# A change to a kernel

A Trainium2 kernel in Tile. Each change is traced through the code before it is run; then its result is given, and at the end why.

## The inputs

From the reference program:

~~~python
D_MODEL = 1024
BATCH = 1
SEQ = 256
DEPTH = 2
N_A_LAYERS = DEPTH // 2
N_B_LAYERS = DEPTH - N_A_LAYERS
N_DENSE_LAYERS = (DEPTH + 1) // 2
N_MOE_LAYERS = DEPTH // 2
SB_HEADS = 16
SB_HEAD_DIM = D_MODEL // SB_HEADS
DIFF_HEADS = 8
DIFF_HEAD_DIM = D_MODEL // (2 * DIFF_HEADS)
DIFF_V_DIM = 2 * DIFF_HEAD_DIM
LAMBDA_INIT_STD = 0.1
ROPE_THETA = 500000.0
ROPE_DIM = DIFF_HEAD_DIM // 4
D_FF_DENSE = 2816
N_EXPERTS = 8
TOP_K = 2
D_FF_EXPERT = 3584
BLOCK = 128
RMS_EPS = 1e-5
kernel_name = "yoco_stickbreaking_diffattn_moe_trunk"
_drawn_inputs = setup_inputs
def setup_inputs(seed: int = 0) -> dict:
    key = jax.random.key(seed)
    ks = jax.random.split(key, 24)
    f32 = jnp.float32
    D = D_MODEL
    def w(k, shape, fan_in):
        return jax.random.normal(k, shape, f32) * (fan_in ** -0.5)
    def gain(k, shape):
        return 1.0 + 0.02 * jax.random.normal(k, shape, f32)
    kv_width = 2 * DIFF_HEADS * DIFF_HEAD_DIM + DIFF_HEADS * DIFF_V_DIM
    return {
        "x": jax.random.normal(ks[0], (BATCH, SEQ, D), f32),
        "sb_norm_g": gain(ks[1], (N_A_LAYERS, D)),
        "sb_w_qkv": w(ks[2], (N_A_LAYERS, D, 3 * SB_HEADS * SB_HEAD_DIM), D),
        "sb_w_o": w(ks[3], (N_A_LAYERS, SB_HEADS * SB_HEAD_DIM, D), SB_HEADS * SB_HEAD_DIM),
        "kv_norm_g": gain(ks[4], (D,)),
        "diff_w_kv": w(ks[5], (D, kv_width), D),
        "diff_norm_g": gain(ks[6], (N_B_LAYERS, D)),
        "diff_w_q": w(ks[7], (N_B_LAYERS, D, 2 * DIFF_HEADS * DIFF_HEAD_DIM), D),
        "diff_lambda_q1": LAMBDA_INIT_STD * jax.random.normal(ks[8], (N_B_LAYERS, DIFF_HEAD_DIM), f32),
        "diff_lambda_k1": LAMBDA_INIT_STD * jax.random.normal(ks[9], (N_B_LAYERS, DIFF_HEAD_DIM), f32),
        "diff_lambda_q2": LAMBDA_INIT_STD * jax.random.normal(ks[10], (N_B_LAYERS, DIFF_HEAD_DIM), f32),
        "diff_lambda_k2": LAMBDA_INIT_STD * jax.random.normal(ks[11], (N_B_LAYERS, DIFF_HEAD_DIM), f32),
        "diff_subln_g": gain(ks[12], (N_B_LAYERS, DIFF_V_DIM)),
        "diff_w_o": w(ks[13], (N_B_LAYERS, DIFF_HEADS * DIFF_V_DIM, D), DIFF_HEADS * DIFF_V_DIM),
        "ffn_norm_g": gain(ks[14], (DEPTH, D)),
        "dense_w_gate_up": w(ks[15], (N_DENSE_LAYERS, D, 2 * D_FF_DENSE), D),
        "dense_w_down": w(ks[16], (N_DENSE_LAYERS, D_FF_DENSE, D), D_FF_DENSE),
        "moe_w_router": w(ks[17], (N_MOE_LAYERS, D, N_EXPERTS), D),
        "moe_w_gate_up": w(ks[18], (N_MOE_LAYERS, N_EXPERTS, D, 2 * D_FF_EXPERT), D),
        "moe_w_down": w(ks[19], (N_MOE_LAYERS, N_EXPERTS, D_FF_EXPERT, D), D_FF_EXPERT),
        "final_norm_g": gain(ks[20], (D,)),
    }
def setup_inputs(seed=0):
    import zlib
    import numpy as np
    out = dict(_drawn_inputs(seed))
    spreads = {}
    factors = {'diff_norm_g': 2.787,
     'diff_lambda_k1': 8.0,
     'diff_lambda_q2': 8.0,
     'final_norm_g': 8.721,
     'diff_subln_g': 3.769}
    for name, (base, spread) in spreads.items():
        noise = np.random.default_rng([zlib.crc32(name.encode()), seed]).standard_normal(out[name].shape)
        drawn = base * np.exp(spread * noise) if base else spread * noise
        out[name] = __import__('jax').numpy.asarray(drawn.astype(out[name].dtype))
    for name, factor in factors.items():
        out[name] = (out[name] * factor).astype(out[name].dtype)
    return out
~~~

## The kernel

This version passes the check below. Parts that the changes do not touch are left out, as marked.

~~~python
import math
from contextlib import ExitStack
import numpy as np
import concourse.bass as bass
import concourse.tile as tile
from concourse import mybir
from concourse._compat import with_exitstack
F32 = mybir.dt.float32
F32R = mybir.dt.float32r
I32 = mybir.dt.int32
AF = mybir.ActivationFunctionType
ALU = mybir.AluOpType
AX = mybir.AxisListType
PSUM = bass.MemoryType.PSUM
D = 1024
S = 256
FF = 2816
NE = 8
# ... lines 19 to 31 left out
def make_consts():
    c = np.zeros((128, N_CONST), np.float32)
    def put(name, a):
        lo, w = _COLS[name]
# ... lines 36 to 53 left out
class Clockwork:
    def __init__(self):
        self.now, self.n, self.due = 0, 0, []
    def later(self, steps, fn, *a):
        self.at(self.now + steps, fn, *a)
    def at(self, step, fn, *a):
        self.due.append((step, self.n, fn, a))
        self.n += 1
    def tick(self):
        self.now += 1
        ready = sorted(x[:2] + (k,) for k, x in enumerate(self.due) if x[0] <= self.now)
        for _, n, _ in ready:
            k = next(k for k, x in enumerate(self.due) if x[1] == n)
            _, _, fn, a = self.due.pop(k)
            fn(*a)
    def flush(self):
        while self.due:
            self.tick()
class Stream:
    def __init__(self, nc, raws, parts, items):
        self.nc, self.raws, self.parts, self.items = nc, raws, parts, items
        self.raw, self.split = {}, {}
# ... lines 76 to 82 left out
            t = self.raws.tile([128, ap.shape[1], ap.shape[2]], F32, name="raw")
# ... lines 84 to 86 left out
    def _split(self):
# ... lines 88 to 90 left out
        if by_column:
            b //= 2
            src = t[:, :, half * b:(half + 1) * b]
        else:
            a //= 2
            src = t[:, half * a:(half + 1) * a]
        hi = self.parts.tile([128, a, b], F32R, name="w_hi")
        lo = self.parts.tile([128, a, b], F32R, name="w_lo")
        self.nc.scalar.copy(hi, src)
        self.nc.vector.tensor_tensor(lo, src, hi.bitcast(F32), op=ALU.subtract)
# ... lines 101 to 111 left out
def trunk(ctx: ExitStack, tc: tile.TileContext, a, cst, out, dbg=None):
    nc = tc.nc
    dbg = dbg or {}
    ctx.enter_context(tc.manual_schedule())
    consts = ctx.enter_context(tc.tile_pool(name="consts", bufs=1))
    raws = ctx.enter_context(tc.tile_pool(name="raws", bufs=RAW_BUFS))
    parts = ctx.enter_context(tc.tile_pool(name="parts", bufs=SPLIT_BUFS))
    work = Clockwork()
    def up(w, col, width=512):
# ... lines 121 to 137 left out
    for part, g in ((0, 0), (1, 0), (0, 1), (1, 1), (2, 0), (2, 1)):
        items += up(wqkv, part * D + g * 512)
# ... lines 140 to 146 left out
    for g in range(2):
        items += up(wq, g * 512) + up(wkv, g * 512)
    for g in range(2):
        items += up(wkv, D + g * 512)
    items += o_loads(wo_b)
    def moe_items():
        r = []
        order = [(e, f) for e in range(NE) for f in range(0, FE, 512)]
        for k in range(len(order) + 1):
            if k < len(order):
                e, f = order[k]
                r += up(egu[e], f) + up(egu[e], FE + f)
            if k:
                e, f = order[k - 1]
                r += down(ed[e], f, 512, False)
        return r
    items += moe_items()
    h = consts.tile([128, 2, D], F32)
    C = consts.tile([128, N_CONST], F32)
# ... lines 166 to 177 stand in the diff
    def const(name):
        lo, w = _COLS[name]
        return C[:, lo:lo + w]
    ident = const("ident")
    nc.vector.memset(grow, 0.0)
    nc.vector.memset(grow0, 0.0)
# ... lines 184 to 190 stand in the diff
    W.start(1)
    nc.sync.dma_start(h[:, :, 512:], x_in[:, :, 512:])
    W.start(2)
# ... lines 194 to 199 stand in the diff
    nc.scalar.preload_act_table_set("natural_log_exp_and_others")
    nc.gpsimd.dma_start(wr, a["moe_w_router"][0].rearrange("(c p) e -> p c e", p=128))
    def late_consts():
        p = zt()
# ... lines 204 to 212 stand in the diff
        nc.vector.tensor_scalar(m[:, :n], ss, 1.0 / width, EPS, op0=ALU.mult, op1=ALU.add)
        nc.gpsimd.tensor_tensor(dst, m[:, :n], half_neg[:, :n], op=ALU.pow)
    def new_ss():
        return rms.tile([128, 2, 2], F32, name="ss")
    def squares(ss, n):
        for t in range(2):
            sq = rms.tile([128, 512], F32, name="sq", bufs=1)
            nc.scalar.activation(sq, h[:, t, n * 512:(n + 1) * 512], AF.Square, accum_out=ss[:, n, t:t + 1])
    def finish_scale(ss, r, rq=None):
        nc.vector.tensor_tensor(ss[:, 0], ss[:, 0], ss[:, 1], op=ALU.add)
        rsqrt(r, ss[:, 0], 2, D)
        if rq is not None:
            nc.vector.tensor_scalar(rq, r, 0.125, None, op0=ALU.mult)
    def new_r():
        return rms.tile([128, 2], F32, name="r"), rms.tile([128, 2], F32, name="rq")
    mm = ctx.enter_context(tc.tile_pool(name="mm", bufs=4, space=PSUM))
    zp = ctx.enter_context(tc.tile_pool(name="z", bufs=3, space=PSUM))
    op = ctx.enter_context(tc.tile_pool(name="o", bufs=1, space=PSUM))
    def zt():
        return zp.tile([128, 512], F32, name="z")
    def mt():
        return mm.tile([128, 512], F32, name="mm")
# ... lines 235 to 238 left out
    def split_t(ps, src, dsts, c0, scale):
        p = ps()
        pv = p.rearrange("p (c n) -> p c n", c=2)
        for c in range(2):
            for t in range(2):
                nc.tensor.transpose(pv[:, c, t * 128:(t + 1) * 128], src(t, c), ident)
        for hi, lo, g in dsts:
# ... lines 246 to 249 left out
            for c in range(2):
                col = gcol[:, g + scale * c:g + scale * c + 1]
# ... lines 252 to 262 left out
    def project(mm, xh, xl, width=512, nsub=4):
        ps = [mm.tile([128, 512], F32, name="mm") for _ in range(2)]
        a_n = 8 // nsub
        for s in range(nsub):
            wh, wl = W.next()
            for t in range(2):
                for k in range(a_n):
                    c = a_n * s + k
                    mm3(ps[t][:, :width], xh[:, c, t * 128:(t + 1) * 128], xl[:, c, t * 128:(t + 1) * 128],
                        wh[:, k], wl[:, k], c == 0, c == 7)
                work.tick()
        return ps
# ... lines 275 to 281 left out
    def transpose_later(dsts, half):
        for q in range(2):
            work.later(2 + q, transpose_q, zt, dsts, 2 * half + q)
    def out_project(oh, ol, ready, between):
        ps = {(n, t): mt() for n in range(2) for t in range(2)}
        def products(n, t, c, wh, wl):
            mm3(ps[n, t], oh[:, c, t * 128:(t + 1) * 128], ol[:, c, t * 128:(t + 1) * 128], wh, wl, c == 0, c == 7)
        for pair in range(4):
            while pair not in ready:
                work.tick()
            for s in range(2):
                wh, wl = W.next()
                for t in range(2):
                    for j in range(2):
                        if pair < 3:
                            products(j, t, 2 * pair + s, wh[:, 0, j * 512:(j + 1) * 512], wl[:, 0, j * 512:(j + 1) * 512])
                        else:
                            products(s, t, 6 + j, wh[:, j], wl[:, j])
                    work.tick()
                if pair == 3:
                    for t in range(2):
                        hs = h[:, t, s * 512:(s + 1) * 512]
                        nc.vector.tensor_tensor(hs, ps[s, t], hs, op=ALU.add)
                    between(s)
    xtp = ctx.enter_context(tc.tile_pool(name="xt", bufs=2))
    def new_xt():
        return (xtp.tile([128, 8, S], F32R, name="x_hi"), xtp.tile([128, 8, S], F32R, name="x_lo"))
    with ExitStack() as st:
        qk = st.enter_context(tc.tile_pool(name="qk_a", bufs=2))
        sc = st.enter_context(tc.tile_pool(name="sc_a", bufs=2))
# ... lines 312 to 319 left out
        ss = new_ss()
# ... lines 321 to 323 left out
        work.later(6, late_consts)
        oh, ol = new_xt()
        def lambdas():
            v = rms.tile([128, 512], F32, name="sq", bufs=1)
            for k, n in enumerate(["q1", "k1", "q2", "k2"]):
                nc.gpsimd.dma_start(v[:, 64 * k:64 * k + 64], a[f"diff_lambda_{n}"].to_broadcast([128, 64]))
            def finish_lambdas():
                for k in range(2):
                    nc.vector.scalar_tensor_tensor(v[:, 256:320], v[:, 128 * k:128 * k + 64], 1.0,
                                                   v[:, 128 * k + 64:128 * k + 128], op0=ALU.mult, op1=ALU.mult,
                                                   accum_out=lam[:, k:k + 1])
                nc.scalar.activation(lam[:, :2], lam[:, :2], AF.Exp)
                nc.vector.tensor_tensor(lam[:, 2:3], lam[:, 1:2], lam[:, 0:1], op=ALU.subtract)
                nc.vector.tensor_scalar(lam[:, 3:4], lam[:, 2:3], -LAMBDA_INIT, None, op0=ALU.add)
            work.later(12, finish_lambdas)
        work.later(7, lambdas)
        def to_heads(ps, scale, eng, dst):
            nat = qk.tile([128, 2, 512], F32, name="nat", bufs=1)
            for t in range(2):
                if eng == "act":
                    nc.scalar.activation(nat[:, t], ps[t], AF.Copy, scale=scale[:, t:t + 1])
                else:
                    nc.vector.tensor_scalar(nat[:, t], ps[t], scale[:, t:t + 1], None, op0=ALU.mult)
            for t in range(2):
                work.later(2 + t, to_t, nat, dst, t)
        def sb_heads(g, qT, kT, v, first, from_values):
            ws, zs, sps = {}, {}, {}
            ob = {}
            def scores(i):
                pr, r0 = i // 2, 64 * (i % 2)
                z = zs[i] = zt()
                q_, k_ = qT[r0:r0 + 64, pr], kT[r0:r0 + 64, pr]
                nc.tensor.matmul(z.rearrange("p (a b) -> p a b", b=256)[:, :, :128], k_[:, :128],
                                 q_.rearrange("p (a b) -> p a b", b=128), start=True, stop=False,
# ... lines 358 to 364 stand in the diff
                nc.scalar.activation(e, e, AF.Ln, bias=1.0)
                sp = sps[i] = sc.tile([128, 384], F32, name="sp")
                nc.vector.scalar_tensor_tensor(sp, z[:, :384], 0.0, e, op0=ALU.max, op1=ALU.add)
            def weights(i):
                z, sp = zs.pop(i), sps.pop(i)
                nc.tensor.matmul(z[:, :384], const("neg_tri"), sp, start=False, stop=False, skip_group_check=True)
                nc.tensor.matmul(z[:, 256:384], const("neg_one"), sp[:, 128:256], start=False, stop=True,
                                 skip_group_check=True)
                w = ws[i] = qk.tile([128, 384], F32, name="w", bufs=9)
                nc.scalar.activation(w, z[:, :384], AF.Exp)
            def values(i):
                w = ws.pop(i)
                if i % 4 == 0:
                    ob[i // 4] = op.tile([128, 512], F32, name="o")
                o = ob[i // 4].rearrange("p (t n) -> p t n", t=2)
                c, d = slice(i * 64, (i + 1) * 64), slice(i % 4 * 64, i % 4 * 64 + 64)
                nc.tensor.matmul(o[:, 0, d], w[:, :128], v[:, 0, c], start=i % 4 == 0, stop=True,
                                 skip_group_check=True)
                nc.tensor.matmul(o[:, 1, d], w[:, 256:384], v[:, 0, c], start=False, stop=False,
                                 skip_group_check=True)
                nc.tensor.matmul(o[:, 1, d], w[:, 128:256], v[:, 1, c], start=False, stop=True,
                                 skip_group_check=True)
            def finish(q):
                nat = qk.tile([128, 2, 256], F32, name="on")
                o = ob.pop(q).rearrange("p (t n) -> p t n", t=2)
                nc.scalar.copy(nat[:, 0], o[:, 0])
                nc.vector.tensor_copy(nat[:, 1], o[:, 1])
                def turn():
                    split_t(tp_a, lambda t, c: nat[:, t, c * 128:(c + 1) * 128], [(oh, ol, None)], 4 * g + 2 * q, 0)
                    o_ready.add(2 * g + q)
                work.later(1, turn)
# ... lines 396 to 404 left out
        o_ready = set()
# ... lines 406 to 409 left out
        for g in range(2):
            qT = qk.tile([128, 4, S], F32, name="qT")
            kT = qk.tile([128, 4, S], F32, name="kT")
# ... lines 413 to 420 left out
        ss = new_ss()
# ... lines 422 to 429 left out
    with ExitStack() as st:
        fb = st.enter_context(tc.tile_pool(name="f_sb", bufs=2))
        r, _ = new_r()
        work.later(6, finish_scale, ss, r)
        hts = {}
        def dense_down(k, after):
            ht, hl = hts.pop(k)
            n_c = f_chunks[k][1] // 128
            for n in range(2):
                ps = [mm.tile([128, 512], F32, name="mm") for _ in range(2)]
# ... lines 440 to 447 left out
                for t in range(2):
                    hs = h[:, t, n * 512:(n + 1) * 512]
                    nc.vector.tensor_tensor(hs, ps[t], hs, op=ALU.add)
                after(n)
        def turn_f(sg, ht, hl, q):
            split_t(zt, lambda t, c: sg[:, t, (2 * q + c) * 128:(2 * q + c + 1) * 128],
                    [(ht, hl, None)], 2 * q, 0)
        n_f = len(f_chunks)
        xk, xq = new_xt(), []
        ss_b = new_ss()
        def after_f(n):
            transpose_later([tuple(xq) + (24,)], n)
            work.later(4, squares, ss_b, n)
        for k in range(n_f + 1):
            if k < n_f:
                n = f_chunks[k][1]
                nsub = 4 if n == 512 else 2
                pg = project(mm, xh, xl, n, nsub)
                sg = fb.tile([128, 2, 512], F32, name="sg")
                for t in range(2):
                    nc.scalar.activation(sg[:, t, :n], pg[t][:, :n], AF.Silu, scale=r[:, t:t + 1])
                pu = project(mm, xh, xl, n, nsub)
                for t in range(2):
                    nc.vector.scalar_tensor_tensor(sg[:, t, :n], pu[t][:, :n], r[:, t:t + 1], sg[:, t, :n],
                                                   op0=ALU.mult, op1=ALU.mult)
                ht = fb.tile([128, 4, S], F32R, name="ht_hi")
                hl = fb.tile([128, 4, S], F32R, name="ht_lo")
                hts[k] = (ht, hl)
                for q in range(n // 256):
                    work.later(2 + q, turn_f, sg, ht, hl, q)
            else:
                xq.extend(new_xt())
                nc.scalar.preload_act_table(AF.Exp)
            if k:
                last = k == n_f
# ... lines 483 to 488 stand in the diff
        r, rq = new_r()
        work.later(6, finish_scale, ss_b, r, rq)
        for q in range(4):
            work.later(4 + 2 * q, transpose_q, zt, [xk + (16,)], q)
        neg_lam = lam[:, 3:4]
        oT = []
        cos4 = const("cos").rearrange("p (t o n) -> p t o n", t=2, o=1)
        sin4 = const("sin").rearrange("p (t o n) -> p t o n", t=2, o=1)
        def to_rotary(ps, scale, dst):
            nat = qk.tile([128, 2, 512], F32, name="nat", bufs=1)
            nc.scalar.activation(nat[:, 0], ps[0], AF.Copy, scale=scale[:, 0:1])
            nc.vector.tensor_scalar(nat[:, 1], ps[1], scale[:, 1:2], None, op0=ALU.mult)
            x4 = nat.rearrange("p t (n d) -> p t n d", d=64)
            rot = sc.tile([128, 2, 8, 16], F32, name="rot", bufs=1)
            nc.vector.tensor_tensor(rot[:, :, :, :8], x4[:, :, :, 8:16],
                                    sin4[:, :, :, :8].to_broadcast([128, 2, 8, 8]), op=ALU.mult)
            nc.vector.tensor_tensor(rot[:, :, :, 8:], x4[:, :, :, :8],
                                    sin4[:, :, :, 8:].to_broadcast([128, 2, 8, 8]), op=ALU.mult)
            nc.vector.tensor_tensor(x4[:, :, :, :16], x4[:, :, :, :16],
                                    cos4.to_broadcast([128, 2, 8, 16]), op=ALU.mult)
            nc.vector.tensor_tensor(x4[:, :, :, :16], x4[:, :, :, :16], rot, op=ALU.add)
            for t in range(2):
                work.later(3 + t, to_t, nat, dst, t)
        tiles = (slice(0, 128), slice(128, 384))
        def diff_heads(g, qT, kT, v, first, from_values):
            es, zs, ws, ob, wts = {}, {}, {}, {}, {}
            def scores(i, j):
                if j == 0:
                    es[i] = ([sc.tile([128, 384], F32, name=f"e{k}", bufs=4 - 2 * k) for k in range(2)],
                             sc.tile([128, 4], F32, name="m"), sc.tile([128, 4], F32, name="s"))
                e, m, s = es[i]
                z = zt()
                q_, k_ = qT[64 * j:64 * j + 64, i], kT[64 * j:64 * j + 64, i]
# ... lines 522 to 528 stand in the diff
                for t in range(2):
                    nc.vector.tensor_reduce(es[i][1][:, 2 * j + t:2 * j + t + 1], zs[i, j][:, tiles[t]], axis=AX.X,
                                            op=ALU.max, negate=True)
            def exps(i, j):
                e, m, s = es[i]
                z = zs.pop((i, j))
                for t in range(2):
                    nc.scalar.activation(e[j][:, tiles[t]], z[:, tiles[t]], AF.Exp,
                                         bias=m[:, 2 * j + t:2 * j + t + 1], accum_out=s[:, 2 * j + t:2 * j + t + 1])
            def weights(i):
                e, _, s = es.pop(i)
                c = sc.tile([128, 4], F32, name="c")
                nc.vector.reciprocal(c, s)
                nc.vector.tensor_scalar(c[:, 2:], c[:, 2:], neg_lam, None, op0=ALU.mult)
                for t in range(2):
                    e0, e1 = e[0][:, tiles[t]], e[1][:, tiles[t]]
                    nc.vector.tensor_scalar(e1, e1, c[:, 2 + t:3 + t], None, op0=ALU.mult)
                    nc.vector.scalar_tensor_tensor(e0, e0, c[:, t:t + 1], e1, op0=ALU.mult, op1=ALU.add)
                ws[i] = e[0]
            def turn(i):
                w = ws.pop(i)
                z = tp_b()
                for c in range(3):
                    nc.tensor.transpose(z[:, c * 128:(c + 1) * 128], w[:, c * 128:(c + 1) * 128], ident)
                wt = wts[i] = qk.tile([128, 384], F32, name="wt", bufs=5)
                nc.scalar.copy(wt, z[:, :384])
            def values(i):
                w = wts.pop(i)
# ... lines 557 to 559 left out
                c, d = slice(i * 128, (i + 1) * 128), slice(i % 2 * 128, i % 2 * 128 + 128)
                nc.tensor.matmul(o[:, 0, d], w[:, :128], v[:, 0, c], start=i % 2 == 0, stop=True,
                                 skip_group_check=True)
                nc.tensor.matmul(o[:, 1, d], w[:, 128:256], v[:, 0, c], start=False, stop=False,
                                 skip_group_check=True)
                nc.tensor.matmul(o[:, 1, d], w[:, 256:384], v[:, 1, c], start=False, stop=True,
                                 skip_group_check=True)
            def finish(q):
                nat = qk.tile([128, 2, 256], F32, name="on")
                ro = sc.tile([128, 2, 2], F32, name="ro")
                o = ob.pop(q).rearrange("p (t n) -> p t n", t=2)
                for t in range(2):
                    sq = rms.tile([128, 512], F32, name="sq", bufs=1)
                    ss = sc.tile([128, 2], F32, name="oss")
# ... lines 574 to 577 left out
                def scaled():
                    nc.vector.tensor_scalar(ro, ro, 1.0 - LAMBDA_INIT, None, op0=ALU.mult)
                    for t in range(2):
                        nc.vector.tensor_tensor(nat[:, t].rearrange("p (i d) -> p i d", d=128),
                                                o[:, t].rearrange("p (i d) -> p i d", d=128),
                                                ro[:, t, :, None].to_broadcast([128, 2, 128]), op=ALU.mult)
                def turn_o():
                    split_t(tp_b, lambda t, c: nat[:, t, c * 128:(c + 1) * 128], [(oT[0], oT[1], 32)], 4 * g + 2 * q, 0)
                    o_ready.add(2 * g + q)
                work.later(2, scaled)
                work.later(4, turn_o)
            last = 0
            for i in range(4):
                k = 3 * i
                for j in range(2):
                    work.at(first + k + j, scores, i, j)
                    work.at(first + k + j + 1, maxima, i, j)
                    work.at(first + k + j + 2, exps, i, j)
                work.at(first + k + 5, weights, i)
                work.at(first + k + 7, turn, i)
                last = max(first + k + 9, from_values + i // 2 * 4, last)
                work.at(last, values, i)
                if i % 2:
                    work.at(last + 1, finish, i // 2)
        o_ready = set()
        def tp_b():
            return mt() if work.now < base + 46 else zt()
        base = work.now
        vs = [qk.tile([128, 2, 512], F32, name="v") for _ in range(2)]
        for g in range(2):
            qT = qk.tile([128, 4, S], F32, name="qT")
            kT = qk.tile([128, 4, S], F32, name="kT")
            to_rotary(project(mm, *xq), rq, qT)
            if g:
                oT.extend(new_xt())
            to_rotary(project(mm, *xk), r, kT)
            diff_heads(g, qT, kT, vs[g], base + 23 + 15 * g, base + 42 + 8 * g)
        for v in vs:
# ... lines 616 to 727 stand in the diff
        def choose(e):
# ... lines 729 to 750 stand in the diff
        def slot_scales(e):
            x = xs[e]
            p = gt()
            s = x["s"].bitcast(F32)
            for t in range(2):
                nc.tensor.matmul(p[:, :2], s[:, t], rg[:, t, e], start=t == 0, stop=bool(t), skip_group_check=True)
            for t in range(2):
                nc.tensor.transpose(p[:, 128 * (t + 1):128 * (t + 2)], s[:, t], ident)
            nc.vector.tensor_copy(x["rg"], p[:, :2])
            nc.scalar.copy(x["st"], p[:, 128:384].rearrange("p (t n) -> p t n", t=2))
        def half_project(x):
            p = mm.tile([128, 512], F32, name="mm")
            for s in range(4):
                wh, wl = W.next()
                for k in range(2):
                    c = 2 * s + k
                    mm3(p, x["hi"][:, c], x["lo"][:, c], wh[:, k], wl[:, k], c == 0, c == 7)
                work.tick()
            return p
        def turn(k, hh):
# ... lines 771 to 776 stand in the diff
            nc.scalar.copy(hi, p)
            nc.vector.tensor_tensor(lo, p, hi.bitcast(F32), op=ALU.subtract)
        def expert_down(k):
            e, f = chunks[k]
            if f == 0:
                acc[e] = [op.tile([128, 512], F32, name="o"), zt()]
            hi, lo = hts.pop(k)
            for j in range(4):
                wh, wl = W.next()
                for n in range(2):
                    cols = slice(n * 512, (n + 1) * 512)
                    mm3(acc[e][n], hi[:, j], lo[:, j], wh[:, 0, cols], wl[:, 0, cols], f == 0 and j == 0,
                        f == FE - 512 and j == 3)
                work.tick()
        def give_back(e):
            x, ps = xs.pop(e), acc.pop(e)
            yh = eb.tile([128, D], F32R, name="ye_hi", bufs=1)
            yl = eb.tile([128, D], F32R, name="ye_lo", bufs=1)
            gate = x["rg"][:, 1:2]
            for n in range(2):
                cols = slice(n * 512, (n + 1) * 512)
                nc.scalar.activation(yh[:, cols], ps[n], AF.Copy, scale=gate)
                nc.vector.scalar_tensor_tensor(yl[:, cols], ps[n], gate, yh[:, cols].bitcast(F32), op0=ALU.mult,
                                               op1=ALU.subtract)
            def put(n, t):
                cols = slice(n * 512, (n + 1) * 512)
                p = gt()
                nc.tensor.matmul(p, x["st"][:, t], yh[:, cols], start=True, stop=False)
                nc.tensor.matmul(p, x["st"][:, t], yl[:, cols], start=False, stop=True)
                nc.vector.tensor_tensor(h[:, t, cols], p, h[:, t, cols], op=ALU.add)
            for n in range(2):
                for t in range(2):
                    work.later(2 + 2 * n + t, put, n, t)
        def prepare(e, at):
            work.later(at, choose, e)
# ... lines 812 to 823 stand in the diff
                    prepare(e + 1, 1)
                pg = half_project(x)
                sg = eb.tile([128, 512], F32, name="sge")
                nc.scalar.activation(sg, pg, AF.Silu, scale=x["rg"][:, 0:1])
                pu = half_project(x)
                nc.vector.scalar_tensor_tensor(sg, pu, x["rg"][:, 0:1], sg, op0=ALU.mult, op1=ALU.mult)
                work.later(3, turn, k, sg)
            else:
                work.tick()
            if k:
                expert_down(k - 1)
                if chunks[k - 1][1] == FE - 512:
# ... lines 836 to 841 stand in the diff
    with tc.If(n_most > 128):
        again = Stream(nc, raws, parts, moe_items())
        again.start()
        experts(128, again)
    r, _ = new_r()
    ss = new_ss()
    for n in range(2):
        squares(ss, n)
    finish_scale(ss, r)
    for t in range(2):
        nc.vector.scalar_tensor_tensor(h[:, t], h[:, t], r[:, t:t + 1], gf, op0=ALU.mult, op1=ALU.mult)
        nc.sync.dma_start(out[0, t * 128:(t + 1) * 128], h[:, t])
_INS = ["x", "sb_norm_g", "sb_w_qkv", "sb_w_o", "kv_norm_g", "diff_w_kv", "diff_norm_g", "diff_w_q",
        "diff_lambda_q1", "diff_lambda_k1", "diff_lambda_q2", "diff_lambda_k2", "diff_subln_g", "diff_w_o",
        "ffn_norm_g", "dense_w_gate_up", "dense_w_down", "moe_w_router", "moe_w_gate_up", "moe_w_down",
        "final_norm_g"]
def kernel(**inputs):
    import concourse.bacc as bacc
    from concourse.bass_utils import run_bass_kernel_spmd
# ... lines 861 to 863 left out
    aps = {k: nc.dram_tensor(k, v.shape, mybir.dt.from_np(v.dtype), kind="ExternalInput").ap()
           for k, v in arrays.items()}
    out = nc.dram_tensor("out", (1, S, D), F32, kind="ExternalOutput").ap()
# ... lines 867 to 870 left out
~~~

## The check

Each version is built for the chip and then run in the instruction-level simulator with its race detector on. The run must end, and the outputs must be finite and agree with the reference within bounds. A version can fail by a data race, a semaphore race, a deadlock, NaN or inf, wrong values, a read of memory that it has not written, or a refusal by the build. The simulator fills memory that was never written with NaN and refuses most reads of bytes that still belong to an earlier tile. Tile gives a tile its slot at its first write; tiles of one tag take their slots in the order in which the code first writes them, while other ready work may be reordered; a deadlock over slots is found when the kernel is built.

## Change 1, to the kernel above

~~~diff
--- before.py
+++ after.py
@@ -166,12 +166,14 @@
     grow = consts.tile([64, 128], F32)
     grow0 = consts.tile([32, 128], F32)
     ident_r = consts.tile([128, 128], F32R)
-    mask_ra = consts.tile([128, 256], F32R)
-    mask_rb = consts.tile([128, 256], F32R)
+    mask_ra = consts.tile([128, 1, 128], F32R)
+    mask_rb = consts.tile([128, 1, 128], F32R)
     gcol = consts.tile([128, 64], F32)
     half_neg = consts.tile([128, 16], F32)
     lam = consts.tile([128, 4], F32)
     wr = consts.tile([128, 8, NE], F32)
+    wr_r = consts.tile([128, 8, 2, NE], F32R)
+    tri_r = consts.tile([128, 2, 128], F32R)
     pos = consts.tile([128, 2, NE], F32)
     rg = consts.tile([128, 2, NE, 2], F32)
     most_i = consts.tile([128, 1], I32)
@@ -184,7 +186,8 @@
     nc.vector.memset(half_neg, -0.5)
     x_in = a["x"][0].rearrange("(t p) d -> p t d", p=128)
     W = Stream(nc, raws, parts, items)
-    gains = [a["sb_norm_g"][0], a["ffn_norm_g"][0], a["kv_norm_g"], a["diff_norm_g"][0]]
+    gains = [a["sb_norm_g"][0], a["ffn_norm_g"][0], a["kv_norm_g"], a["diff_norm_g"][0],
+             a["ffn_norm_g"][1]]
     nc.scalar.dma_start(grow0[0:8], gains[0].rearrange("(c p) -> c p", p=128))
     nc.sync.dma_start(h[:, :, :512], x_in[:, :, :512])
     nc.scalar.dma_start(ident, cst[:, :128])
@@ -194,6 +197,7 @@
     for k in range(1, 4):
         nc.scalar.dma_start(grow[8 * k:8 * k + 8], gains[k].rearrange("(c p) -> c p", p=128))
     nc.scalar.dma_start(grow[32:33], a["diff_subln_g"])
+    nc.scalar.dma_start(grow[40:48], gains[4].rearrange("(c p) -> c p", p=128))
     W.start(3)
     nc.sync.dma_start(C[:, 128:], cst[:, 128:])
     W.start()
@@ -204,9 +208,12 @@
         nc.tensor.transpose(p[:, :64], grow, ident[:64, :64])
         nc.vector.tensor_copy(gcol[:, 8:], p[:, 8:64])
         nc.scalar.copy(ident_r, ident)
-        for k in range(2):
-            nc.scalar.copy(mask_ra[:, k * 128:(k + 1) * 128], const("mask_a"))
-            nc.scalar.copy(mask_rb[:, k * 128:(k + 1) * 128], const("mask_b"))
+        nc.scalar.copy(mask_ra[:, 0], const("mask_a"))
+        nc.scalar.copy(mask_rb[:, 0], const("mask_b"))
+        nc.scalar.copy(tri_r[:, 0], const("before"))
+        nc.scalar.copy(tri_r[:, 1], const("one"))
+        nc.scalar.copy(wr_r[:, :, 0], wr)
+        nc.vector.tensor_tensor(wr_r[:, :, 1], wr, wr_r[:, :, 0].bitcast(F32), op=ALU.subtract)
     rms = ctx.enter_context(tc.tile_pool(name="rms", bufs=2))
     def rsqrt(dst, ss, n, width):
         m = rms.tile([128, 16], F32, name="ms")
@@ -358,7 +365,8 @@
                                  skip_group_check=True)
                 nc.tensor.matmul(z[:, 128:256], k_[:, 128:], q_[:, 128:], start=False, stop=False,
                                  skip_group_check=True)
-                nc.tensor.matmul(z[:, :256], ident_r, mask_ra, start=False, stop=False, skip_group_check=True)
+                nc.tensor.matmul(z[:, :256].rearrange("p (a b) -> p a b", a=2), ident_r,
+                                 mask_ra.to_broadcast([128, 2, 128]), start=False, stop=False, skip_group_check=True)
                 e = sc.tile([128, 384], F32, name="e")
                 nc.scalar.activation(e, z[:, :384], AF.Abs)
                 nc.scalar.activation(e, e, AF.Exp, scale=-1.0)
@@ -483,6 +491,7 @@
                 dense_down(k - 1, after_f if last else lambda n: None)
     if "h2" in dbg:
         nc.sync.dma_start(dbg["h2"].rearrange("(t p) d -> p t d", p=128), h)
+    attention = []
     with ExitStack() as st:
         qk = st.enter_context(tc.tile_pool(name="qk_b", bufs=2))
         sc = st.enter_context(tc.tile_pool(name="sc_b", bufs=2))
@@ -522,7 +531,7 @@
                 nc.tensor.matmul(z[:, :128], q_[:, :128], k_[:, :128], start=True, stop=False, skip_group_check=True)
                 nc.tensor.matmul(z[:, 128:384], q_[:, 128:], k_, start=False, stop=False, skip_group_check=True)
                 nc.tensor.matmul(z.rearrange("p (a b) -> p a b", b=256)[:, :, :128], ident_r,
-                                 mask_rb.rearrange("p (a b) -> p a b", a=2), start=False, stop=True,
+                                 mask_rb.to_broadcast([128, 2, 128]), start=False, stop=True,
                                  skip_group_check=True)
                 zs[i, j] = z
             def maxima(i, j):
@@ -616,112 +625,103 @@
             ps = project(mm, *xk)
             nc.scalar.activation(v[:, 0], ps[0], AF.Copy, scale=r[:, 0:1])
             nc.vector.tensor_scalar(v[:, 1], ps[1], r[:, 1:2], None, op0=ALU.mult)
-        gn = qk.tile([128, 2, 512], F32, name="qT")
-        nc.gpsimd.dma_start(gn.rearrange("p n d -> p (n d)"), a["ffn_norm_g"][1:2].to_broadcast([128, D]))
-        hg = []
-        ss = rms.tile([128, 2, 2], F32, name="ss")
-        hgs = {}
-        pls = []
-        def norm_half(n):
-            if not pls:
-                pls.append(op.tile([128, 512], F32, name="o"))
-            hgs[n] = qk.tile([128, 2, 512], F32, name="kT")
-            for t in range(2):
-                nc.vector.tensor_tensor(hgs[n][:, t], h[:, t, n * 512:(n + 1) * 512], gn[:, n], op=ALU.mult)
-            squares(ss, n)
-        def logits_half(n):
-            xt = qk.tile([128, 2, 4, 128], F32, name="v")
-            for t in range(2):
-                p = zt().rearrange("p (c n) -> p c n", c=4)
-                for c in range(4):
-                    nc.tensor.transpose(p[:, c], hgs[n][:, t, c * 128:(c + 1) * 128], ident)
-                if t:
-                    nc.vector.tensor_copy(xt[:, t], p)
-                else:
-                    nc.scalar.copy(xt[:, t], p)
-            for t in range(2):
-                for c in range(4):
-                    nc.tensor.matmul(pls[0][:, 8 * t:8 * t + 8], xt[:, t, c], wr[:, 4 * n + c],
-                                     start=n == 0 and t == 0 and c == 0, stop=n == 1 and c == 3,
-                                     skip_group_check=True)
-        def split_half(n):
-            if not hg:
-                hg.extend(x.rearrange("p c k -> p (c k)").rearrange("p (t d) -> p t d", t=2) for x in new_xt())
-            hg_hi, hg_lo = hg
-            for t in range(2):
-                cols = slice(n * 512, (n + 1) * 512)
-                nc.scalar.copy(hg_hi[:, t, cols], hgs[n][:, t])
-                nc.vector.tensor_tensor(hg_lo[:, t, cols], hgs[n][:, t], hg_hi[:, t, cols].bitcast(F32),
-                                        op=ALU.subtract)
-        def after_o(n):
-            if n == 0:
-                work.later(1, norm_half, 0)
-                work.later(3, logits_half, 0)
-                work.later(3, split_half, 0)
-            else:
-                norm_half(1)
-        out_project(*oT, o_ready, after_o)
-        work.flush()
-        logits_half(1)
-        r, _ = new_r()
-        finish_scale(ss, r)
-        lg = sc.tile([128, 2, NE], F32, name="lg", bufs=1)
+        attention.extend([st.pop_all()])
+    xT = new_xt()
+    ss = new_ss()
+    hg, pls = [], []
+    eb = None
+    route = {}
+    def after_b(n):
+        nonlocal eb
+        if n == 0:
+            attention.pop().close()
+            eb = ctx.enter_context(tc.tile_pool(name="expert", bufs=2))
+            route["gn"] = eb.tile([128, 2, 512], F32, name="g", bufs=1)
+            nc.gpsimd.dma_start(route["gn"].rearrange("p n d -> p (n d)"),
+                                a["ffn_norm_g"][1:2].to_broadcast([128, D]))
+        transpose_later([xT + (40,)], n)
+        work.later(4, squares, ss, n)
+    out_project(*oT, o_ready, after_b)
+    nc.scalar.preload_act_table(AF.Silu)
+    if "h3" in dbg:
+        nc.sync.dma_start(dbg["h3"].rearrange("(t p) d -> p t d", p=128), h)
+    r, _ = new_r()
+    hg_hi, hg_lo = (x.rearrange("p c k -> p (c k)").rearrange("p (t d) -> p t d", t=2) for x in new_xt())
+    def logits(n):
+        if not pls:
+            pls.append(op.tile([128, 512], F32, name="o"))
+        p = pls[0]
         for t in range(2):
-            nc.vector.tensor_scalar(lg[:, t], pls[0][:, 8 * t:8 * t + 8], r[:, t:t + 1], None, op0=ALU.mult)
+            for c in range(4 * n, 4 * n + 4):
+                cols = slice(t * 128, (t + 1) * 128)
+                nc.tensor.matmul(p[:, 16 * t:16 * t + 16], xT[0][:, c, cols],
+                                 wr_r[:, c].rearrange("p k e -> p (k e)"), start=c == 0 and t == 0,
+                                 stop=False, skip_group_check=True)
+                nc.tensor.matmul(p[:, 16 * t:16 * t + 8], xT[1][:, c, cols], wr_r[:, c, 0], start=False,
+                                 stop=c == 7, skip_group_check=True)
+    def split_half(n):
+        cols = slice(n * 512, (n + 1) * 512)
+        for t in range(2):
+            x = eb.tile([128, 512], F32, name="sge")
+            nc.vector.tensor_tensor(x, h[:, t, cols], route["gn"][:, n], op=ALU.mult)
+            nc.scalar.copy(hg_hi[:, t, cols], x)
+            nc.vector.tensor_tensor(hg_lo[:, t, cols], x, hg_hi[:, t, cols].bitcast(F32), op=ALU.subtract)
+    def small(name, shape, dtype=F32):
+        route[name] = eb.tile(shape, dtype, name=name, bufs=1)
+        return route[name]
+    def choice():
+        lg = small("lg", [128, 2, NE])
+        pv = pls[0][:, :32].rearrange("p (t k e) -> p t k e", t=2, k=2)
+        nc.vector.tensor_copy(lg, pv[:, :, 0])
+        nc.vector.tensor_tensor(lg, pv[:, :, 1], lg, op=ALU.add)
         li = lg[:, :, :, None].to_broadcast([128, 2, NE, NE])
         lj = lg[:, :, None, :].to_broadcast([128, 2, NE, NE])
-        gtr = sc.tile([128, 2, NE, NE], F32, name="gtr", bufs=1)
-        eqr = sc.tile([128, 2, NE, NE], F32, name="eqr", bufs=1)
+        gtr = small("gtr", [128, 2, NE, NE])
+        eqr = small("eqr", [128, 2, NE, NE])
         less = const("less").rearrange("p (o i j) -> p o i j", o=1, i=NE).to_broadcast([128, 2, NE, NE])
         nc.vector.tensor_tensor(eqr, lj, li, op=ALU.is_equal)
         nc.vector.tensor_tensor(eqr, eqr, less, op=ALU.mult)
         nc.vector.tensor_tensor(gtr, lj, li, op=ALU.is_gt)
         nc.vector.tensor_tensor(gtr, gtr, eqr, op=ALU.add)
-        rank = sc.tile([128, 2, NE], F32, name="rank", bufs=1)
+        rank = small("rank", [128, 2, NE])
         nc.vector.tensor_reduce(rank, gtr, axis=AX.X, op=ALU.add)
-        sel = sc.tile([128, 2, NE], F32, name="sel", bufs=1)
-        nc.vector.tensor_scalar(sel, rank, 2.0, None, op0=ALU.is_lt)
+        nc.vector.tensor_scalar(small("sel", [128, 2, NE], F32R), rank, 2.0, None, op0=ALU.is_lt)
+    def positions():
+        sel = route["sel"]
         pc = zt()
         for t in range(2):
             o = pc[:, 8 * t:8 * t + 8]
-            nc.tensor.matmul(o, const("before"), sel[:, t], start=t == 0, stop=not t, skip_group_check=True)
-        nc.tensor.matmul(pc[:, 8:16], const("one"), sel[:, 0], start=False, stop=True, skip_group_check=True)
+            nc.tensor.matmul(o, tri_r[:, 0], sel[:, t], start=t == 0, stop=not t, skip_group_check=True)
+        nc.tensor.matmul(pc[:, 8:16], tri_r[:, 1], sel[:, 0], start=False, stop=True, skip_group_check=True)
         for t in range(2):
-            nc.tensor.matmul(pc[:, 16:24], const("one"), sel[:, t], start=False, stop=bool(t), skip_group_check=True)
-        sel2 = sel.rearrange("p t e -> p (t e)")
+            nc.tensor.matmul(pc[:, 16:24], tri_r[:, 1], sel[:, t], start=False, stop=bool(t), skip_group_check=True)
         pos2 = pos.rearrange("p t e -> p (t e)")
-        nc.vector.scalar_tensor_tensor(pos2, pc[:, :16], 1.0, sel2, op0=ALU.add, op1=ALU.mult)
+        nc.vector.scalar_tensor_tensor(pos2, pc[:, :16], 1.0, sel.bitcast(F32).rearrange("p t e -> p (t e)"),
+                                       op0=ALU.add, op1=ALU.mult)
         nc.vector.tensor_scalar(pos2, pos2, -1.0, None, op0=ALU.add)
-        def gates():
-            most = sc.tile([128, 1], F32, name="most", bufs=1)
-            nc.vector.tensor_reduce(most, pc[:, 16:24], axis=AX.X, op=ALU.max)
-            nc.vector.tensor_copy(most_i, most)
-            top = sc.tile([128, 2], F32, name="top", bufs=1)
-            tot = sc.tile([128, 2], F32, name="tot", bufs=1)
-            nc.vector.tensor_reduce(top, lg, axis=AX.X, op=ALU.max, negate=True)
-            for t in range(2):
-                nc.scalar.activation(lg[:, t], lg[:, t], AF.Exp, bias=top[:, t:t + 1])
-            nc.scalar.preload_act_table(AF.Silu)
-            nc.vector.tensor_tensor(lg, lg, sel, op=ALU.mult)
-            nc.vector.tensor_reduce(tot, lg, axis=AX.X, op=ALU.add)
-            nc.vector.reciprocal(tot, tot)
-            for t in range(2):
-                nc.vector.tensor_copy(rg[:, t, :, 0], r[:, t:t + 1].to_broadcast([128, NE]))
-                nc.vector.tensor_scalar(rg[:, t, :, 1], lg[:, t], tot[:, t:t + 1], None, op0=ALU.mult)
-        split_half(1)
-        hg_hi, hg_lo = hg
-        gates()
-    if "h3" in dbg:
-        nc.sync.dma_start(dbg["h3"].rearrange("(t p) d -> p t d", p=128), h)
-    eb = ctx.enter_context(tc.tile_pool(name="expert", bufs=2))
-    x_all = [x.rearrange("p c (e n) -> p e c n", e=2) for x in new_xt()]
+        most = small("most", [128, 1])
+        nc.vector.tensor_reduce(most, pc[:, 16:24], axis=AX.X, op=ALU.max)
+        nc.vector.tensor_copy(most_i, most)
+    def gates():
+        lg, sel = route["lg"], route["sel"].bitcast(F32)
+        for t in range(2):
+            nc.vector.tensor_scalar(lg[:, t], lg[:, t], r[:, t:t + 1], None, op0=ALU.mult)
+        top, tot = small("top", [128, 2]), small("tot", [128, 2])
+        nc.vector.tensor_reduce(top, lg, axis=AX.X, op=ALU.max, negate=True)
+        for t in range(2):
+            nc.scalar.activation(lg[:, t], lg[:, t], AF.Exp, bias=top[:, t:t + 1])
+        nc.scalar.preload_act_table(AF.Silu)
+        nc.vector.tensor_tensor(lg, lg, sel, op=ALU.mult)
+        nc.vector.tensor_reduce(tot, lg, axis=AX.X, op=ALU.add)
+        nc.vector.reciprocal(tot, tot)
+        for t in range(2):
+            nc.vector.tensor_copy(rg[:, t, :, 0], r[:, t:t + 1].to_broadcast([128, NE]))
+            nc.vector.tensor_scalar(rg[:, t, :, 1], lg[:, t], tot[:, t:t + 1], None, op0=ALU.mult)
     def gt():
         return zt()
     def tt():
         return mm.tile([128, 512], F32, name="mm")
-    gf = eb.tile([128, D], F32, name="gf", bufs=1)
-    nc.gpsimd.dma_start(gf, a["final_norm_g"].rearrange("(o d) -> o d", o=1).to_broadcast([128, D]))
-    def experts(slot0, W, tick_hook=None):
+    def experts(slot0, W):
         chunks = [(e, f) for e in range(NE) for f in range(0, FE, 512)]
         per = FE // 512
         xs, acc, hts = {}, {}, {}
@@ -729,22 +729,24 @@
             x = xs[e] = {}
             x["s"] = eb.tile([128, 2, 128], F32R, name="pick")
             x["st"] = eb.tile([128, 2, 128], F32R, name="pick_t")
-            x["hi"], x["lo"] = (v[:, e % 2] for v in x_all)
+            x["hi"], x["lo"] = (eb.tile([128, 8, 128], F32R, name=f"xe_{k}") for k in ("hi", "lo"))
             x["rg"] = eb.tile([128, 2], F32, name="rge")
             slots = const("slots")[:, slot0:slot0 + 128]
             for t in range(2):
                 nc.vector.tensor_scalar(x["s"][:, t], slots, pos[:, t, e:e + 1], None, op0=ALU.is_equal)
+        def pick(p, e, hi, lo, col):
+            n = 0
+            for c in range(4):
+                cols = slice(col + c * 128, col + (c + 1) * 128)
+                for src in (hi, lo):
+                    for t in range(2):
+                        nc.tensor.matmul(p[:, c], src[:, t, cols], xs[e]["s"][:, t], start=n == 0, stop=n % 4 == 3,
+                                         skip_group_check=True)
+                        n += 1
         def gather(e, q):
             x = xs[e]
             p = gt().rearrange("p (c n) -> p c n", c=4)
-            n = 0
-            for c in range(4):
-                col = slice((4 * q + c) * 128, (4 * q + c + 1) * 128)
-                for src in (hg_hi, hg_lo):
-                    for t in range(2):
-                        nc.tensor.matmul(p[:, c], src[:, t, col], x["s"][:, t], start=n == 0, stop=n % 4 == 3,
-                                         skip_group_check=True)
-                        n += 1
+            pick(p, e, hg_hi, hg_lo, 512 * q)
             hi, lo = x["hi"][:, 4 * q:4 * q + 4], x["lo"][:, 4 * q:4 * q + 4]
             nc.scalar.copy(hi, p)
             nc.vector.tensor_tensor(lo, p, hi.bitcast(F32), op=ALU.subtract)
@@ -771,6 +773,8 @@
             p = tt().rearrange("p (c n) -> p c n", c=4)
             for c in range(4):
                 nc.tensor.transpose(p[:, c], hh[:, c * 128:(c + 1) * 128], ident)
+            split_turned(k, p)
+        def split_turned(k, p):
             hi = eb.tile([128, 4, 128], F32R, name="he_hi")
             lo = eb.tile([128, 4, 128], F32R, name="he_lo")
             hts[k] = (hi, lo)
@@ -812,12 +816,43 @@
             work.later(at + 1, gather, e, 0)
             work.later(at + 3, gather, e, 1)
             work.later(at + 5, slot_scales, e)
-        choose(0)
-        gather(0, 0)
-        gather(0, 1)
-        slot_scales(0)
+        def whole():
+            for n, at in ((0, 4), (1, 6)):
+                work.later(at, logits, n)
+                work.later(at + 3, split_half, n)
+            work.later(6, finish_scale, ss, r)
+            work.later(8, choice)
+            work.later(10, positions)
+            work.later(11, gates)
+            work.later(12, choose, 0)
+            work.later(12, gather, 0, 0)
+            work.later(14, gather, 0, 1)
+            work.later(15, slot_scales, 0)
+            pg = project(mm, *xT)
+            sg = eb.tile([128, 2, 512], F32, name="g", bufs=1)
+            for t in range(2):
+                nc.scalar.activation(sg[:, t], pg[t], AF.Silu, scale=r[:, t:t + 1])
+            pu = project(mm, *xT)
+            hi, lo = (eb.tile([128, 8, 128], F32R, name=f"xe_{k}").rearrange("p c n -> p (c n)")
+                      .rearrange("p (t f) -> p t f", t=2) for k in ("hi", "lo"))
+            for t in range(2):
+                nc.vector.scalar_tensor_tensor(sg[:, t], pu[t], r[:, t:t + 1], sg[:, t], op0=ALU.mult, op1=ALU.mult)
+                nc.scalar.copy(hi[:, t], sg[:, t])
+                nc.vector.tensor_tensor(lo[:, t], sg[:, t], hi[:, t].bitcast(F32), op=ALU.subtract)
+            work.later(4, turn_whole, hi, lo)
+        def turn_whole(hi, lo):
+            p = tt().rearrange("p (c n) -> p c n", c=4)
+            pick(p, 0, hi, lo, 0)
+            split_turned(0, p)
+        if slot0:
+            choose(0)
+            gather(0, 0)
+            gather(0, 1)
+            slot_scales(0)
         for k in range(len(chunks) + 1):
-            if k < len(chunks):
+            if k == 0 and not slot0:
+                whole()
+            elif k < len(chunks):
                 e, f = chunks[k]
                 x = xs[e]
                 if f == 512 * (per - 2) and e + 1 < NE:
@@ -836,6 +871,8 @@
                     give_back(chunks[k - 1][0])
         work.flush()
     experts(0, W)
+    gf = eb.tile([128, D], F32, name="g", bufs=1)
+    nc.gpsimd.dma_start(gf, a["final_norm_g"].rearrange("(o d) -> o d", o=1).to_broadcast([128, D]))
     if "h4" in dbg:
         nc.sync.dma_start(dbg["h4"].rearrange("(t p) d -> p t d", p=128), h)
     n_most = nc.values_load(most_i[0:1, 0:1], min_val=0, max_val=S)
~~~

### Trace

1. The hunks, in the diff's order.
- Constants: `mask_ra`, `mask_rb` become [128,1,128] F32R. `wr_r` [128,8,2,8] and `tri_r` [128,2,128] are new.
- Gains: a fifth gain goes to `grow[40:48]`.
- `late_consts`: fills the masks, `tri_r` and `wr_r`.
- `scores` (both): masks are broadcast to [128,2,128].
- Attention B: `st.pop_all()` keeps qk_b and sc_b open until `after_b(0)`, which then opens `eb` and DMAs `route["gn"]`, tag "g", bufs=1.
- Router: `logits` on `pls` (tag "o"), `split_half` (tag "sge", bufs 2), `choice`, `positions` (tag "z"), `gates`.
- Experts: `xe_hi`/`xe_lo` tags replace `x_all`; `pick` and `split_turned` are factored out. `whole`/`turn_whole` handle chunk 0 on all 256 tokens, with `sg` in tag "g". `gf` moves behind `experts(0, W)`, tag "g".

2. Constants. Net growth in `consts` is 512 + 1024 - 1024 = 512 bytes per partition, which is small. Who writes each new operand before its first read? `late_consts` writes `tri_r`, `wr_r` and both masks; `wr` is loaded by `nc.gpsimd.dma_start(wr, ...)` and "before", "one" come with `C`. A zero step on a moving operand is only a read that repeats. This closes.

3. Gains. `grow` has 64 rows; rows 8 to 31, 32 and 40 to 47 are loaded, the rest is zero from the memset. `nc.vector.tensor_copy(gcol[:, 8:], p[:, 8:64])` puts gain 4 at columns 40 to 47, and `xT + (40,)` reads from 40. This agrees.

4. Pool lifetime. `after_b(0)` runs from `between(s)` in pair 3, after `while pair not in ready`, so `turn_o` for the last quarter, the last reader of `nat`, is already traced. Closing qk_b and sc_b there strands no later access in the printed lines. For "x_hi", `oT` follows `xq`, `xT` follows `xk`, and hg follows `oT`, whose last read is in `out_project`. Two slots suffice.

5. The clock, with T the value of `work.now` at `between(0)`. Two ticks later `between(1)` runs at T+2. Transposes are due at T+2, T+3, T+4, T+5; squares at T+4 and T+6. `whole` begins at T+2, because nothing between them ticks. Hence logits 0 is at T+6, logits 1 at T+8, split_half 0 at T+9, split_half 1 at T+11, finish_scale at T+8, choice at T+10, positions at T+12, gates at T+13, choose and gather 0 at T+14, gather 1 at T+16, slot_scales at T+17.

6. Does `project(mm, *xT)` read before the transposes? It ticks once per t, so 8 ticks: T+3 to T+10. At s=0 it needs chunks 0,1 (T+2); at s=1 chunks 2,3 (T+3, reached after the first tick); at s=2 chunks 4,5 (T+4); at s=3 chunks 6,7 (T+5). All are traced earlier. `r` is written at T+8, before the Silu at T+10. This closes.

7. Router arithmetic. The first matmul has start at c=0, t=0 on columns 0:16 and, as the Trainium skill's PSUM page says, clears the bits of the whole bank in those quadrants. Columns 16:32 then overwrite first and accumulate afterwards. Columns k=0 hold hi·wh + lo·wh and k=1 hold hi·wl. `choice` copies one part to SBUF before adding, so no VectorE instruction has two PSUM tensor inputs. Rank does not change under the positive factor r, and `gates` applies r later. Counts from `tri_r` and `sel` are small integers. The values hold.

8. `pick` contracts tokens: `src[:, t, cols]` against `xs[e]["s"][:, t]` gives f on partitions and slots on columns, the layout `turn` had. `turn_whole` is due at T+18+4 = T+22, during k=1's first `half_project`; `expert_down(0)` comes after both half projects, so `hts[0]` exists. For xe tags: expert 0 is first written at T+14, `whole`'s pair after T+18, and expert 1 finds the slot that `turn_whole` has freed, as slots come from a free pool. PSUM: "mm" holds pg and pu, two each of four.

9. Tag "g", bufs=1. First tile: `route["gn"]`, written in `after_b(0)`. Its readers are `nc.vector.tensor_tensor(x, h[:, t, cols], route["gn"][:, n], ...)` in split_half 0 (T+9) and split_half 1 (T+11). Second tile: `sg`, first written by `nc.scalar.activation(sg[:, t], pg[t], AF.Silu, ...)` immediately after the first project, at T+10. Is the first tile finished by then? No: the two multiplies of split_half 1 are issued one tick later, in the second project.

10. The wait this makes. The Silu needs the slot, so it waits for both multiplies of split_half 1. On VectorE the order in the code is multiply t=0, subtract t=0, multiply t=1, subtract t=1. Subtract t=0 reads `hg_hi`, written by `nc.scalar.copy(hg_hi[:, t, cols], x)`, a ScalarE instruction that the code issues after the Silu. So ScalarE: Silu waits for multiply t=1. VectorE: multiply t=1 stands behind subtract t=0, which waits for the copy. The copy stands behind the Silu. That is a cycle if each engine follows the code's order.

11. Can the order be changed? `ctx.enter_context(tc.manual_schedule())` asks for the author's order, and the whole `Clockwork` exists to place instructions on each engine. The Trainium skill calls the ScalarE and VectorE queues strict FIFO, so the hardware cannot lift the copy over the Silu. A build that moved ready copies ahead would escape; the data dependences alone are not cyclic, since split_half needs h, gn and an "sge" slot, none of which waits for the Silu. The printed lines do not show that manual scheduling allows it.

12. Remaining place: `gf` takes "g" after `experts(0, W)`, when `sg` is long finished. Space for `eb` cannot be totalled, since `RAW_BUFS` and `SPLIT_BUFS` are left out; the xe tags add 16 KiB after qk_b and sc_b have been given back.

13. Weighing. Masks, gains, clock order of xT, router sums and gathers close. The one fault is the single "g" slot, whose second tile is written at T+10 while the first is read until T+11, with a ScalarE–VectorE loop across it. The forecast is a deadlock over slots found at the build; the remaining doubt is whether the builder reorders the ready copies.

Verdict before the run: it deadlocks (chance of passing: 33 in 100).

### Result

The version deadlocked.

~~~text
DeadlockException: Deadlock detected!
Tile raw_3955 (needed by I-3956, InstDMACopy from kernel.py::84) is waiting for a slot of tag 'raw' (without tag= or offset=, a tile's tag is its name) of pool 'raws' (bufs=9); all of that tag's slots are held by raw_3226, raw_3295, raw_3389, raw_3512, raw_3607, raw_3666, raw_3728, raw_3789, raw_3875.
Tile g_3946 (needed by I-3947, InstActivation from kernel.py::834) is waiting for a slot of tag 'g' (without tag= or offset=, a tile's tag is its name) of pool 'expert' (bufs=1); all of that tag's slots are held by g_3749.
If the tiles on a line above must be live at the same time, raise bufs= for their tag or give some of them another tag.
  line 904, in kernel: with tile.TileContext(nc) as tc:
~~~

## Trying a fix

Steps 9 to 11 found it: g_3749 is `route["gn"]`, still held for split_half 1, and g_3946 is `sg`, wanted by the Silu I-3947. The nine held 'raw' slots behind raw_3955 likely follow from the stalled ScalarE. Splitting one tick earlier restores the order.

~~~diff
--- before.py
+++ after.py
@@ -820,5 +820,5 @@
             for n, at in ((0, 4), (1, 6)):
                 work.later(at, logits, n)
-                work.later(at + 3, split_half, n)
+                work.later(at + 2, split_half, n)
             work.later(6, finish_scale, ss, r)
             work.later(8, choice)
~~~

Split_half 1 moves from T+11 to T+10, the last tick inside the first project, so its multiplies, copies and subtracts stand before the Silu that takes the single "g" slot. Residual adds to `h` end by T+2, and the hg slots are free after `out_project`. No space is added; both "sge" slots turn over in code order. The doubt is a later fault, such as another slot, hidden behind this one. Chance of passing: 82 in 100.

The patched version passed the check.

The run confirms that one step earlier suffices in the simulator; the patched version was not run on a chip. It cures the fault for the check and keeps "g" at one slot. It gives up one step of delay for both halves, though `split_half` 0 at T+9 already preceded the Silu. No step is left between `split_half` 1 and that Silu. The patch does not touch `raws`, so the pass shows that the raw wait was no separate fault; it does not show that the wait came through ScalarE.

## Why change 1 failed

The rule, from the code's order and the build's message: under `manual_schedule()` with one slot, no use of the old tile may stand behind the first write of the next tile on that write's engine, or wait on work that does. It is safe when every use of the old tile precedes that write.

Before the change, `gn` was a tile of `qk_b` under the tag "qT", and both splits were issued before `experts` began, so no Silu of the experts competed for its slot.

On a chip. The build stops while the instructions are being ordered, so no program exists and nothing reaches a chip.

The trace in hindsight. The decisive steps are 9 and 10, which hold: the single "g" slot, the Silu at T+10 against the reader at T+11, and the loop between ScalarE and VectorE.

Step 10 leaves out the weight splits in `Stream`, which also use both engines; how far ahead they run is in left-out lines. Step 11 read `manual_schedule()` from its name and left open a build that reorders; the result settles that this build did not escape. Step 6 relies on the left-out `transpose_q`, and step 12 could not total `eb`; the patched version's pass settles both for the check. The trace did not foresee the "raw" line.

To carry over. When a deferred reader and a new tile share a one-buffer tag under a hand-made schedule, count the clock step of the old tile's last reader and of the new tile's first write. If the reader is later, or comes later in the code at the same step, see whether it stands behind that write on its engine, or whether its engine chain waits on work that does.
